# A change to a kernel

A Trainium2 kernel in Tile. Each change is traced through the code before it is run; then its result is given, and at the end why.

## The inputs

From the reference program:

~~~python
D_MODEL = 1024
BATCH = 1
SEQ = 512
DEPTH = 2
GRID_W = 64
CTX_LEN = 256
HEAD_DIM = 64
N_HEADS_A = 8
N_KV_A = 2
N_HEADS_B = 8
N_HEADS_C = 8
N_KV_C = 2
MIX_WIDTH = HEAD_DIM * (N_HEADS_A + N_HEADS_B + N_HEADS_C)
Q_BLOCK = 128
NB_ROWS = 8
NB_COLS = 16
WINDOW = 128
ROPE_THETA = 10000.0
EPS = 1e-6
IN_SIZES = (
    N_HEADS_A * HEAD_DIM, N_KV_A * HEAD_DIM, N_KV_A * HEAD_DIM,
    N_HEADS_B * HEAD_DIM, N_HEADS_B * HEAD_DIM, N_HEADS_B * HEAD_DIM,
    N_HEADS_C * HEAD_DIM, N_KV_C * HEAD_DIM, N_KV_C * HEAD_DIM,
    MIX_WIDTH,
)
IN_WIDTH = sum(IN_SIZES)
kernel_name = "hybrid_parallel_groups_flow_backbone"
_drawn_inputs = setup_inputs
def setup_inputs(seed: int = 0) -> dict:
    key = jax.random.key(seed)
    ks = jax.random.split(key, 14)
    f32 = jnp.float32
    n_rel = (2 * NB_ROWS - 1, 2 * NB_COLS - 1)
    return {
        "x": jax.random.normal(ks[0], (BATCH, SEQ, D_MODEL), f32),
        "c": jax.random.normal(ks[1], (BATCH, D_MODEL), f32),
        "ctx": jax.random.normal(ks[2], (BATCH, CTX_LEN, D_MODEL), f32),
        "c_ctx": jax.random.normal(ks[3], (D_MODEL,), f32),
        "norm_w": 1.0 + 0.05 * jax.random.normal(ks[4], (DEPTH, D_MODEL), f32),
        "ada_w": jax.random.normal(ks[5], (DEPTH, D_MODEL, 3 * D_MODEL), f32) * D_MODEL ** -0.5,
        "ada_b": 0.02 * jax.random.normal(ks[6], (DEPTH, 3 * D_MODEL), f32),
        "w_in": jax.random.normal(ks[7], (DEPTH, D_MODEL, IN_WIDTH), f32) * D_MODEL ** -0.5,
        "w_out": jax.random.normal(ks[8], (DEPTH, MIX_WIDTH, D_MODEL), f32) * MIX_WIDTH ** -0.5,
        "q_norm_a": 1.0 + 0.05 * jax.random.normal(ks[9], (DEPTH, HEAD_DIM), f32),
        "k_norm_a": 1.0 + 0.05 * jax.random.normal(ks[10], (DEPTH, HEAD_DIM), f32),
        "rpb_b": 0.1 * jax.random.normal(ks[11], (DEPTH, N_HEADS_B) + n_rel, f32),
        "sink_c": 0.5 * jax.random.normal(ks[12], (DEPTH, N_HEADS_C), f32),
        "final_norm_w": 1.0 + 0.05 * jax.random.normal(ks[13], (D_MODEL,), f32),
    }
def setup_inputs(seed=0):
    import zlib
    import numpy as np
    out = dict(_drawn_inputs(seed))
    spreads = {}
    factors = {'norm_w': 2.723,
     'ada_b': 2.702,
     'q_norm_a': 8.0,
     'k_norm_a': 8.0,
     'rpb_b': 8.0,
     'sink_c': 64.0}
    for name, (base, spread) in spreads.items():
        noise = np.random.default_rng([zlib.crc32(name.encode()), seed]).standard_normal(out[name].shape)
        drawn = base * np.exp(spread * noise) if base else spread * noise
        out[name] = __import__('jax').numpy.asarray(drawn.astype(out[name].dtype))
    for name, factor in factors.items():
        out[name] = (out[name] * factor).astype(out[name].dtype)
    return out
~~~

## The kernel

This version passes the check below. Parts that the changes do not touch are left out, as marked.

~~~python
from contextlib import ExitStack
import numpy as np
import concourse.bacc as bacc
import concourse.bass as bass
import concourse.tile as tile
from concourse import mybir
from concourse.bass_utils import run_bass_kernel_spmd
from concourse.masks import make_identity
F32 = mybir.dt.float32
F32R = mybir.dt.float32r
BF16 = mybir.dt.bfloat16
AF = mybir.ActivationFunctionType
OP = mybir.AluOpType
AX = mybir.AxisListType
PSUM = bass.MemoryType.PSUM
D = 1024
KT = 8
NT = 512
NCX = 256
NA = NT + NCX
HD = 64
FT = 12
EPS = 1e-6
NEG = -1.0e30
RPB = 8 * 15 * 31
RPAD = 32
FT_ORDER = (4, 5, 6, 7, 0, 8, 1, 9, 2, 10, 3, 11)
PLAN = [(None, [("g", 0), ("b", 0), ("v", 0)], (0, 18)),
# ... lines 29 to 39 left out
KEEP = 3
LATER = (5, 6, 7)
AT_ONCE = (2, 3)
RSPAN = 7 * 31 + 48
CFG = dict(lead=6.0, hp=600, hpf=600, pj=2, T=2, O=1, P=5, qt=5, kt=4, vt=4, gt=3, wh=5, ws=3, pt=3, bm=2, tA=1, OT=1, u=1, tl=1, ab="pj", tR=1, map={}, ada=2, h0=300, h1=1000, a0=9, H=2, hr=0, cp="A", cv="A", w0="D", w1="D", w2=(("D", "D"), ("D", "D")), hb="D", ws_="P")
WT_A_KV, WT_A, WT_BV, WT_BG = 0, 1, 5, 7
WF_BQ, WF_BK, WF_CQ, WF_CK, WF_CV, WF_CG = 0, 4, 8, 12, 13, 14
SM_C, SM_NW, SM_AB, SM_FW = 0, 16, 32, 80
SM_N = 88
BC_QN, BC_KN, BC_SINK = 0, 128, 256
BC_N = 272
EN = dict(qdk="D", q0="D", q1="P", q2="P", q3="P", cqlo="P", cklo="P", ckcp="D", cr0="P", cr1="P", cr2="P", sq="D", spl="DP", fin="P", tab="P")
def body(tc, xT, small, bcast, rpb, adaw, adat, wt, wf, wo, trigA, trigC, mskB, mskC, outT):
    nc = tc.nc
    es = ExitStack()
    const = es.enter_context(tc.tile_pool(name="const", bufs=1))
    wpool = es.enter_context(tc.tile_pool(name="w", bufs=CFG["wh"]))
    hpool = es.enter_context(tc.tile_pool(name="h", bufs=16))
    qkv = es.enter_context(tc.tile_pool(name="qkv", bufs=1))
    dram = es.enter_context(tc.tile_pool(name="dram", bufs=1, space=bass.MemoryType.DRAM))
    ps = es.enter_context(tc.tile_pool(name="ps", bufs=1, space=PSUM))
    ident = const.tile([128, 128], F32)
    make_identity(nc, ident)
    identr = const.tile([128, 128], F32R)
    nc.vector.tensor_copy(identr, ident)
    sm = const.tile([128, SM_N], F32)
    nc.sync.dma_start(sm, small)
    bc = const.tile([128, BC_N], F32)
    nc.sync.dma_start(bc, bass.AP(tensor=bcast.tensor, offset=bcast.offset, ap=[[0, 128], [1, BC_N]]))
    ones = const.tile([128, 2], F32)
    nc.vector.memset(ones, 1.0)
    mhalf = const.tile([128, 8], F32)
    nc.vector.memset(mhalf, -0.5)
    onesw = const.tile([128, 64], F32)
    nc.vector.memset(onesw, 1.0)
    negsink = const.tile([128, 16], F32)
    nc.vector.tensor_scalar(negsink, bc[:, BC_SINK:BC_SINK + 16], -1.0, None, op0=OP.mult)
    def pj():
        return ps.tile([128, 512], F32, name="pj", bufs=CFG["pj"])
    Sbig = ps.tile([128, 1536], F32)
    def psT():
        return ps.tile([128, 512], F32, name="T", bufs=CFG["T"])
    def after(inst, name):
        tc.add_manual_dep(inst.ins, name, mybir.DependencyInfo(mybir.DependencyClass.NoSync,
                                                               mybir.DependencyReason.DATA), reason="bank")
    Obig = ps.tile([128, 512], F32)
    opv = {"half": 0}
    def psO():
        return Obig
    def half_O():
        opv["half"] ^= 1
        return Obig[:, 256 * opv["half"]:256 * opv["half"] + 256]
    silu_c = const.tile([128, KT, 2], F32)
    th_c = const.tile([128, KT, 2], F32)
# ... lines 94 to 97 left out
    modT = {(l, t): const.tile([128, KT, 2], F32, name=f"mod{l}_{t}") for l in range(2) for t in range(3)}
    ADA = [((0, 1, j), (0, 0, j)) for j in range(KT)]
    ADA += [((l, t, j), (l, t, j + 1)) for l, t in ((0, 2), (1, 1)) for j in range(0, KT, 2)]
    DOT_AT = {(1, 0): 0, (1, 2): 8}
    spread = dram.tile([128, 2 * D], F32, name="spread")
    def spread_silu(i, pool):
        T = psT()
        for k in range(4):
            nc.tensor.transpose(T[:, k * 128:(k + 1) * 128],
                                silu_c[:, 4 * (i % 2) + k, i // 2:i // 2 + 1].to_broadcast([128, 128]), ident)
        sb = pool.tile([128, 512], F32, name="spr", bufs=2)
        nc.scalar.activation(sb, T, AF.Copy)
        nc.sync.dma_start(spread[:, i * 512:(i + 1) * 512], sb)
    def aside(to, src):
        i = nc.sync.dma_start(to, src)
        if pace["sp"]:
            after(i, pace["sp"])
    def dot(l, third, j, s, half, w, row, pool):
        m = modT[l, third][:, j, s:s + 1]
        n = row.shape[-1]
        junk = pool.tile([128, n], BF16, name=f"junk{n}", tag="adasb" if pool is wpool else f"junk{n}", bufs=1)
        c = SM_AB + l * 24 + third * 8 + j
        return nc.vector.tensor_tensor_reduce(out=junk, in0=w, in1=row, op0=OP.mult, op1=OP.add, scale=1.0,
                                              scalar=m if half else sm[:, c:c + 1], accum_out=m)
    class Dots:
        def __init__(self):
            self.jobs = [(h, j) for h in range(2) for j in range(KT)]
            self.n = self.at = self.wait = 0
            self.room = [qkv.tile([128, 3, 512], F32, name="dots", tag="vt", bufs=CFG["vt"]) for _ in range(2)]
            self.rows(0)
            for _ in range(3):
                self.load()
        def load(self):
            if self.n < len(self.jobs):
                half, j = self.jobs[self.n]
                aside(self.slot(self.n), adat[DOT_AT[1, 2] + j, :, half * 512:half * 512 + 512])
                self.n += 1
        def rows(self, half):
            aside(self.room[0][:, 0], spread[:, half * 512:half * 512 + 512])
        def slot(self, n):
            n %= 4
            return self.room[n > 0][:, n - 1 if n else 2]
# ... lines 140 to 152 left out
    def ada_load(k, pool, tag, bufs):
        sts = []
        for half in range(2):
            st = pool.tile([128, 4, 256], F32, name="ada", tag=tag, bufs=bufs)
            nc.sync.dma_start(st, adaw[k, half])
            sts.append(st)
        return sts
    def ada(k, sts, bank):
# ... lines 161 to 170 left out
        sb = wpool.tile([128, 256], F32, name="adasb", bufs=1)
# ... lines 172 to 186 left out
    abw = const.tile([128, 2, 2, KT], F32)
# ... lines 188 to 194 left out
    def split(src, shape, room=None):
        hi, lo = room or [wpool.tile([128, 512], F32R, name=n) for n in ("wh", "wl")]
        nc.scalar.activation(hi, src, AF.Copy)
        wlo["n"] += 1
        eng = nc.vector if wlo["by"][wlo["n"] % len(wlo["by"])] == "D" else nc.gpsimd
        eng.tensor_sub(lo, src, hi.bitcast(F32))
        a, b = shape
        return hi.rearrange("p (a b) -> p a b", a=a), lo.rearrange("p (a b) -> p a b", a=a)
    def load_w1(dram_ap, i, shape):
        st = wpool.tile([128, 512], F32, name="ws", bufs=CFG["ws"])
        pace["sp"] = nc.sync.dma_start(st, dram_ap[:, i * 512:(i + 1) * 512]).ins.name
        return split(st, shape)
    def load_w(dram_ap, shape):
        return [load_w1(dram_ap, i, shape) for i in range(2)]
    def load_wf(l, s):
        return load_w(wf[l, s], (4, 128))
    def load_wt(l, s):
        return load_w(wt[l, s, 0], (2, 256)) + load_w(wt[l, s, 1], (2, 256))
    hh, hl = {}, {}
    turn = {}
    def en(kind):
        turn[kind] = turn.get(kind, -1) + 1
        return nc.vector if EN[kind][turn[kind] % len(EN[kind])] == "D" else nc.gpsimd
    def cols(h, c0, n):
        return h[0][:, c0:c0 + n] if c0 < NT else h[1][:, c0 - NT:c0 - NT + n]
    def new_hL():
        t = hpool.tile([128, 64 + NT], F32R, name="hL")
        return t[:, 64:64 + NT], t
    def new_h():
        lat, wide = new_hL()
        return [lat, hpool.tile([128, NCX], F32R, name="hC"), wide]
    def wrap_h(kt):
        for h in (hh, hl):
            t = h[kt][2]
            nc.scalar.activation(t[:, 0:64], t[:, NT:NT + 64].bitcast(F32), AF.Copy)
    def paced(mm, i):
        if i % 3 == 0 and pace["at"]:
            after(mm, pace["at"])
    def off_tile(h, t):
        return h[2][:, t * 128:t * 128 + 128] if t < 4 else cols(h, t * 128, 128)
# ... lines 235 to 237 left out
        for c0, n in ((0, NT), (NT, NCX)):
# ... lines 239 to 253 left out
    behind = {}
    def proj_t(l, s, tiles, bank, done, tok=None):
        tok = tok or (lambda h, t: cols(h, t * 128, 128))
        banks = early.pop(("t", s), None)
# ... lines 258 to 272 left out
    def add_sq(sums, x, kt, n, pool, bank=psO):
        sq = pool.tile([128, NT], F32, name="sq", bufs=3)
# ... lines 275 to 285 left out
    def rstd_rows(pss, n, pool, out):
        k = n // 128
        rstd = pool.tile([128, 4], F32, name="rstd", bufs=3)
        i = nc.vector.tensor_scalar(rstd[:, 0:k], pss[:, 0:2 * k].rearrange("p (t s) -> p t s", s=2)[:, :, 0],
                                    1.0 / D, EPS, op0=OP.mult, op1=OP.add)
        behind["rstd"] = i.ins.name
        i = nc.gpsimd.tensor_tensor(rstd[:, 0:k], rstd[:, 0:k], mhalf[:, 0:k], op=OP.pow)
        behind["pow"] = i.ins.name
        if out is None:
            return rstd
        rstd_across(rstd, n, out)
        return out
    def rstd_across(rstd, n, out):
        return [nc.tensor.transpose(out[:, t * 128:(t + 1) * 128], rstd[:, t:t + 1].to_broadcast([128, 128]), ident)
                for t in range(n // 128)]
    xsrc = {0: [xT[kt * 128:(kt + 1) * 128, :] for kt in range(KT)]}
    SETS = ((0, NT), (NT, NA))
    with tc.tile_pool(name="p0", bufs=1, reuse_waits="tile") as p0:
        xs = {}
        rb = {}
        def load_x(s):
            c0, c1 = SETS[s]
            for kt in range(KT):
                x = p0.tile([128, c1 - c0], F32, name=f"x{s}", bufs=8)
                nc.sync.dma_start(x, xT[kt * 128:(kt + 1) * 128, c0:c1])
                xs[s, kt] = x
        def norm_x(s):
            n = SETS[s][1] - SETS[s][0]
            sums = []
            for kt in range(KT):
                add_sq(sums, xs[s, kt], kt, n, p0, lambda: Obig[:, s * 8:])
            r = p0.tile([128, n], F32, name=f"rb{s}")
            nc.scalar.activation(r, rstd_rows(sums[1], n, p0, Sbig[:, s * 512:s * 512 + n])[:, 0:n], AF.Copy)
            rb[s] = r
        def make_h(kt, s):
            A, B = [modT[0, t][:, kt, s:s + 1] for t in (1, 0)]
            n = SETS[s][1] - SETS[s][0]
            x = xs[s, kt]
            nc.vector.scalar_tensor_tensor(x, x, A, rb[s], op0=OP.mult, op1=OP.mult)
            nc.scalar.activation(hh[kt][s], x, AF.Identity, bias=B)
            if kt % 2 == s:
                nc.vector.scalar_tensor_tensor(hl[kt][s], x, B, hh[kt][s].bitcast(F32), op0=OP.add, op1=OP.subtract)
            else:
                nc.gpsimd.tensor_scalar(x, x, B, None, op0=OP.add)
                nc.gpsimd.tensor_sub(hl[kt][s], x, hh[kt][s].bitcast(F32))
# ... lines 331 to 339 left out
        def part(key, out, a, b, kt, i):
            begin = kt == 0 and key not in opened
            mm = nc.tensor.matmul(out, a, b, start=begin, stop=(kt == KT - 1 and i == 2), skip_group_check=True)
            if begin:
                opened[key] = mm
            elif kt == 0:
                after(mm, opened[key].ins.name)
# ... lines 347 to 374 left out
    def newQ():
        return qkv.tile([128, NA], F32R, name="qt", bufs=CFG["qt"])
    def newK():
        return qkv.tile([128, 2, NA], F32R, name="kt", bufs=CFG["kt"])
    def newV():
        return qkv.tile([128, 6, 2, 2, 64], F32R, name="vt", bufs=CFG["vt"])
    def new_u(j):
        if j in (7, 8):
            t = newK()
            return [[(0, t[:, x])] for x in range(2)]
        if j == 9:
            t = qkv.tile([128, 2, NA], F32R, name="ut", tag="vt", bufs=CFG["vt"])
            return [[(0, t[:, x])] for x in range(2)]
        if j == 10:
            return [[(0, newQ())] for x in range(2)]
        return [[(0, a), (NT, b)] for a, b, _ in (new_h(), new_h())]
    def split_u(t, uf, n, k, end=False):
        for (c0, hi), (_, lo) in zip(*t):
            c1 = min(n, c0 + hi.shape[-1])
            if c0 < n:
                nc.scalar.activation(hi[:, 0:c1 - c0], uf[:, c0:c1], AF.Copy)
                (nc.vector if end else en("spl")).tensor_sub(lo[:, 0:c1 - c0], uf[:, c0:c1], hi[:, 0:c1 - c0].bitcast(F32))
    def reload(l, j, pool):
        n = NT if l else NA
        ft = FT_ORDER[j]
        uf = pool.tile([128, NA], F32, name="uf", tag="gt", bufs=CFG["gt"])
        t = new_u(j)
        nc.sync.dma_start(uf[:, 0:n], udram[l, ft][:, 0:n])
        split_u(t, uf, n, j)
        ua[0][ft], ua[1][ft] = t
    def ucols(t, c0, n):
        b, tile_ = [x for x in t if x[0] <= c0][-1]
        return tile_[:, c0 - b:c0 - b + n]
    def load_wo(l, d, room=None):
        w = {}
        for i in (1, 0, 2):
            st = wpool.tile([128, 512], F32, name="ws", bufs=CFG["ws"])
            pace["sp"] = nc.sync.dma_start(st, wo[l, d, i]).ins.name
            w[i] = split(st, (4, 128), room and room())
        return w
    def out_mm(p, w, ft, c0, n, behind_mm=None):
        wh, wl = w[ft // 4]
        r = ft % 4
        for i, (a, b) in enumerate(((wh, 0), (wh, 1), (wl, 0))):
            mm = nc.tensor.matmul(p[:, 0:n], a[:, r, :], ucols(ua[b][ft], c0, n),
                                  start=(ft == FT_ORDER[0] and i == 0), stop=(ft == FT_ORDER[-1] and i == 2))
            if i == 0 and (behind_mm or pace["at"]):
                after(mm, behind_mm or pace["at"])
# ... lines 423 to 437 left out
    for l in range(2):
        last = l == 1
        with tc.tile_pool(name=f"p1_{l}", bufs=1, reuse_waits="tile") as p1:
            mixers(tc, nc, l, last, p1, ps, const, dict(locals()))
        with tc.tile_pool(name=f"p2_{l}", bufs=1, reuse_waits="tile") as p2:
            gate = modT[l, 2]
            banks = {"n": 0}
            def out_bank():
                banks["n"] += 1
                return out_banks[(banks["n"] + 1) % len(out_banks)]()
            def kept():
                t = p2.tile([128, 2, 512], F32R, name="kept", tag="room", bufs=3 * len(LATER))
                return t[:, 0], t[:, 1]
            def block(d, s, xs, sums, w):
                c0, c1 = SETS[s]
                n = c1 - c0
                xr = p2.tile([128, NT], F32, name="xr", bufs=3)
# ... lines 455 to 463 left out
                x = p2.tile([128, n], F32, name=f"xn{s}", bufs=8)
# ... lines 465 to 467 left out
                if s == 0:
                    xd = dram.tile([128, NT], F32, name=f"x1_{d}")
# ... lines 470 to 473 left out
            def normed(kt, s, y, rb, behind=None):
# ... lines 475 to 481 left out
                for h in (hh, hl):
                    if s:
                        h[kt][1] = hpool.tile([128, n], F32R, name="hC")
                    else:
                        h[kt][0], h[kt][2] = new_hL()
                B = modT[1, 0][:, kt, s:s + 1]
# ... lines 488 to 491 left out
            def scale_out(X, out, fw, c0, n, rb, k):
                e = nc.scalar if c0 else nc.sync
                keep = p2.tile([128, n], F32, name="rbl", bufs=2)
# ... lines 495 to 507 left out
            def finish_result():
                X = p2.tile([128, KT, NT], F32, name="X")
                sums = None
                for d in range(KT):
                    xr = p2.tile([128, NT], F32, name="xr", bufs=3)
# ... lines 513 to 526 left out
                    sq = p2.tile([128, NT], F32, name="sq", bufs=3)
# ... lines 528 to 548 left out
                for g_i, (c0, n, bank, b2) in enumerate(parts):
# ... lines 550 to 557 left out
                    sq = p2.tile([128, n], F32, name=f"sqp{g_i}")
# ... lines 559 to 576 left out
            def dot_begin():
                for s in range(2):
                    rows.append(p2.tile([128, D], F32, name="row", tag="room", bufs=3 * len(LATER)))
                    aside(rows[s], spread[:, s * D:(s + 1) * D])
                dot_load(0)
                dot_load(1)
            def dot_load(j):
                if j < KT:
                    dw[j] = p2.tile([128, D], F32, name="dw", tag="room", bufs=3 * len(LATER))
                    aside(dw[j], adat[DOT_AT[1, 0] + j])
            def dot_step(j):
                if j < KT:
                    for s in range(2):
                        dot(1, 0, j, s, 0, dw[j], rows[s], p2)
                    dot_load(j + 2)
            dn = {"n": 0}
            def dot_next():
                dot_step(dn["n"])
                dn["n"] += 1
            def factors(s):
                n = SETS[s][1] - SETS[s][0]
                rb = rstd_rows(sums[s][1], n, p2, psT())
                if s == 0:
                    keep = p2.tile([128, NT], F32, name="rbl")
                    nc.scalar.activation(keep, rb, AF.Copy)
                    rb = keep
                made[s] = [(xs[s][d], rb) for d in range(KT)]
            held = {}
            ws_ = {}
            def load_next(d):
                if d < KT and d not in heads:
                    ws_[d] = load_wo(l, d, kept if d in LATER else None)
            n_dots = {(2, 0): 1, (2, 1): 1, (3, 0): 1, (3, 1): 2, (4, 0): 3}
            def out_block(d, s, w):
                block(d, s, xs[s], sums[s], w)
                for _ in range(n_dots.get((d, s), 0)):
                    dot_next()
# ... lines 614 to 634 left out
def mixers(tc, nc, l, last, p1, ps, const, env):
# ... lines 636 to 644 left out
    def slot(name, dt=F32):
        tag = CFG["map"].get(name, name)
        return p1.tile([128, NA], dt, name=name, tag=tag, bufs=CFG[tag])
    newQ, newK, newV = [g_[k] for k in ("newQ", "newK", "newV")]
    def newG():
        return slot("gt")
    turns = {}
    def copy(out, src, kind):
        n = turns[kind] = turns.get(kind, -1) + 1
        if CFG[kind][n % len(CFG[kind])] == "A":
            nc.scalar.activation(out, src, AF.Copy)
        else:
            nc.vector.tensor_copy(out, src)
    tabs = {}
    def tables_a(l, j):
        base = slot("P").rearrange("p (c t f) -> p c t f", c=2, f=64)
        nc.sync.dma_start(base, trigA)
        nw = p1.tile([128, 64], F32, name="nw", bufs=1)
        off = (BC_QN, BC_KN)[j]
        nc.vector.tensor_scalar(nw, bc[:, off + l * 64:off + l * 64 + 64], 0.125 if j == 0 else 1.0, None,
                                op0=OP.mult)
        for c in range(2):
            t = tabs["qk"[j], c] = p1.tile([128, 6, 64], F32, name=f"tab{j}{c}", tag=f"tab{c}" if j else f"tabq{c}", bufs=1)
            en("tab").tensor_mul(t, base[:, c], nw[:, None, :].to_broadcast([128, 6, 64]))
    def rope_a(p, t2, j, e):
        src = p[:, :, 0:128].rearrange("p t (h f) -> p t h f", h=2)
        if e is nc.gpsimd:
            qs = p1.tile([128, 4, 64], F32, name="qs", bufs=2)
            nc.scalar.activation(qs.rearrange("p (t h) f -> p t h f", t=2), src, AF.Copy)
            src = qs.rearrange("p (t h) f -> p t h f", t=2)
        sq = p1.tile([128, 4, 64], F32, name="tA", bufs=CFG["tA"])
        t1 = p1.tile([128, 4, 64], F32, name="tC", bufs=1)
        t2_ = p1.tile([128, 4, 64], F32, name="tB", bufs=CFG["tA"])
# ... lines 678 to 685 left out
        ss = p1.tile([128, 4], F32, name="ssA", bufs=2)
# ... lines 687 to 693 left out
    def a_kv(bank):
        kd = [newK() for _ in range(2)]
        V = newV()
        def done(p, t2):
# ... lines 698 to 701 left out
            for t in range(2):
                qd = p1.tile([128, 2, 2, 2, 64], F32R, name="qd", bufs=2)
# ... lines 704 to 706 left out
                T = psT()
# ... lines 708 to 711 left out
                for h in range(2):
                    nc.scalar.activation(kd[h][:, :, (t2 + t) * 128:(t2 + t + 1) * 128],
                                         T[:, h * 256:(h + 1) * 256].rearrange("p (x c) -> p x c", x=2), AF.Copy)
        yield from proj_t(l, WT_A_KV, 6, bank, done)
        return kd, V
    def v_copy(V, src, t2):
        src = src.rearrange("p t (h f) -> p t h f", h=2)
        hi = V[:, t2:t2 + 2, :, 0, :]
        copy(hi, src, "cv")
        nc.vector.tensor_sub(V[:, t2:t2 + 2, :, 1, :], src, hi.bitcast(F32))
    def g_silu(G, p, t2, off=128):
        src = p[:, :, off:off + 128]
        th = p1.tile([128, 2, 128], F32, name="th", bufs=1)
        nc.scalar.activation(th, src, AF.Tanh, scale=0.5)
        nc.vector.scalar_tensor_tensor(G[:, t2 * 128:(t2 + 2) * 128].rearrange("p (t c) -> p t c", t=2), th, 1.0,
                                       src, op0=OP.add, op1=OP.mult)
    def a_pair(i, bank):
        Q = [newQ() for _ in range(2)]
        G = newG()
        def done(p, t2):
# ... lines 732 to 734 left out
            g_silu(G, p, t2)
            t1 = next(r)
            qd = p1.tile([128, 4, 128], F32R, name="qd", bufs=2)
            nc.scalar.activation(qd[:, :, 0:64], t1, AF.Copy)
            e.tensor_sub(qd[:, :, 64:128], t1, qd[:, :, 0:64].bitcast(F32))
            T = psT()
            for t in range(2):
                for h in range(2):
                    nc.tensor.transpose(T[:, (2 * h + t) * 128:(2 * h + t + 1) * 128].bitcast(F32R),
                                        qd[:, 2 * t + h], identr)
            for h in range(2):
                nc.scalar.activation(Q[h][:, t2 * 128:(t2 + 2) * 128], T[:, h * 256:(h + 1) * 256], AF.Copy)
        yield from proj_t(l, WT_A + i, nq, bank, done)
        return Q, G
    def b_qk(i, bank):
        Q = [newQ() for _ in range(2)]
        def done_q(p, c0, n):
            for h in range(2):
                o, x = 64 * h, 64 * (1 - h)
                nc.scalar.activation(Q[h][o:o + 64, c0:c0 + n], p[o:o + 64], AF.Copy, scale=0.125)
                nc.vector.scalar_tensor_tensor(Q[h][x:x + 64, c0:c0 + n], p[o:o + 64], 0.125,
                                               Q[h][o:o + 64, c0:c0 + n].bitcast(F32),
                                               op0=OP.mult, op1=OP.subtract)
        yield from proj_f(l, WF_BQ + i, need_cq, bank, done_q)
        K = [newK() for _ in range(2)]
        def done_k(p, c0, n):
            for h in range(2):
                o, x = 64 * h, 64 * (1 - h)
                k = K[h]
                nc.scalar.activation(k[o:o + 64, 0, c0:c0 + n], p[o:o + 64], AF.Copy)
                nc.vector.tensor_sub(k[o:o + 64, 1, c0:c0 + n], p[o:o + 64], k[o:o + 64, 0, c0:c0 + n].bitcast(F32))
                nc.vector.tensor_copy(k[x:x + 64, :, c0:c0 + n], k[o:o + 64, :, c0:c0 + n].bitcast(F32))
        yield from proj_f(l, WF_BK + i, True, bank, done_k)
        return Q, K
    def b_v(m, bank):
        V = [newV() for _ in range(2)]
        def done(p, t2):
            for x in range(2):
                v_copy(V[x], p[:, :, x * 128:x * 128 + 128], t2)
        yield from proj_t(l, WT_BV + m, 6, bank, done, g_["off_tile"])
        return V
    def b_g(m, bank):
        G = [newG() for _ in range(2)]
        def done(p, t2):
            for x in range(2):
                g_silu(G[x], p, t2, x * 128)
        yield from proj_t(l, WT_BG + m, nq, bank, done)
        return G
    def tables_c():
        for c in range(2):
            t = p1.tile([128, NT], F32, name=f"tabx{c}", tag=f"tab{c}", bufs=1)
            nc.sync.dma_start(t, trigC[c])
            tabs["C", c] = t
    def rowmajor(ap):
        return ap.rearrange("p (r c) -> p c r", r=8)
    def colmajor(ap):
        return ap.rearrange("p (c r) -> p c r", r=8)
    def rope_c(s, scale, need_ctx, bank):
        q = p1.tile([128, NT], F32, name="tA", bufs=CFG["tA"])
        r = slot("tR")
        def done(p, c0, n):
            if c0:
                nc.scalar.activation(r[:, NT:NA], p, AF.Copy, scale=scale)
            else:
                nc.scalar.activation(rowmajor(q), colmajor(p), AF.Copy, scale=scale)
        yield from proj_f(l, s, need_ctx, bank, done)
        sw = p1.tile([128, NT], F32, name="tB", bufs=CFG["tA"])
# ... lines 802 to 807 left out
    def c_q(i, bank):
        r = yield from rope_c(WF_CQ + i, 0.125, need_cq, bank)
        Q = [newQ() for _ in range(2)]
        for h in range(2):
            o, x = 64 * h, 64 * (1 - h)
            nc.scalar.activation(Q[h][o:o + 64, 0:ncol], r[o:o + 64, 0:ncol], AF.Copy)
            en("cqlo").tensor_sub(Q[h][x:x + 64, 0:ncol], r[o:o + 64, 0:ncol], Q[h][o:o + 64, 0:ncol].bitcast(F32))
        return Q
    def c_kv(bank):
        r = yield from rope_c(WF_CK, 1.0, True, bank)
        K = [newK() for _ in range(2)]
# ... lines 819 to 825 left out
        def done(p, c0, n):
            if c0:
                nc.scalar.activation(v[:, NT:NA], p, AF.Copy)
            else:
                nc.scalar.activation(rowmajor(v[:, 0:NT]), colmajor(p), AF.Copy)
        yield from proj_f(l, WF_CV, True, bank, done)
        V = newV()
        for t2 in range(0, 6, 2):
            T = psT()
# ... lines 835 to 838 left out
    def c_g(i, bank):
        G = p1.tile([128, NA], F32, name="gc", tag="bm", bufs=CFG["bm"])
        def done(p, c0, n):
            th = p1.tile([128, NT], F32, name="th", bufs=1)
            nc.scalar.activation(th[:, 0:n], p, AF.Tanh, scale=0.5)
            nc.vector.scalar_tensor_tensor(G[:, c0:c0 + n], th[:, 0:n], 1.0, p, op0=OP.add, op1=OP.mult)
        yield from proj_f(l, WF_CG + i, need_cq, bank, done)
        return G
    def c_pair(i, bank):
        Q = yield from c_q(i, bank)
        G = yield from c_g(i, bank)
        return Q, G
    def newP():
        return slot("P")
    def pt_copy(T, n):
        hi = p1.tile([128, 512], F32R, name="pth", bufs=CFG["pt"])
        lo = p1.tile([128, 512], F32R, name="ptl", bufs=CFG["pt"])
        copy(hi[:, 0:n], T[:, 0:n], "cp")
        i = nc.vector.tensor_sub(lo[:, 0:n], T[:, 0:n], hi[:, 0:n].bitcast(F32))
        pace["dve"] = i.ins.name
        return hi, lo
    def mul(*args, **kw):
        m = nc.tensor.matmul(*args, **kw)
        pace["pe"] = m.ins.name
        return m
    def turn(*args, **kw):
        m = nc.tensor.transpose(*args, **kw)
        pace["pe"] = m.ins.name
        return m
    def pv(O, v, pt, o, c0, n, first, final):
        for x in range(2):
            a = mul(O if c0 is None else O[:, c0:c0 + n], v, pt[x][:, o:o + n], start=first and x == 0,
                                 stop=final and x == 1, skip_group_check=True)
            if first and x == 0 and "last" in opv:
                after(a, opv["last"])
            if final and x == 1:
                opv["last"] = a.ins.name
    def o_out(O, OT, h, c0, n):
        tmp = p1.tile([64, 512], F32, name="otmp", bufs=1)
        nc.scalar.activation(tmp[:, 0:n], O[64:128, 0:n], AF.Copy)
        nc.vector.tensor_add(OT[64 * h:64 * h + 64, c0:c0 + n], O[0:64, 0:n], tmp[:, 0:n])
    third = {"n": 2}
    def sbank():
        k = third["n"] = (third["n"] + 1) % 3
        return Sbig[:, k * 512:(k + 1) * 512]
    class Unit:
        def __init__(self, c, h, K, v, sink=None, bm=None, tiles=()):
            self.c, self.h, self.Q, self.K, self.v, self.sink, self.bm, self.tiles = \
                c, h, c["Q"][h], K, v, sink, bm, tiles
        def stat(self, name, i, n=1):
            if name not in self.c:
                self.c[name] = p1.tile([128, 12], F32, name=name, bufs=2)
            return self.c[name][:, self.h * 6 + i:self.h * 6 + i + n]
        def OT(self):
            if "OT" not in self.c:
                self.c["OT"] = slot("OT")
            return self.c["OT"]
    def ahead(steps):
        late = None
        for turns, sums, t in steps:
            pt = turns()
            yield t
            if late:
                late[0](late[1])
                yield late[2]
            late = sums, pt, t
        late[0](late[1])
        yield late[2]
    class CtxUnit(Unit):
        def scores(self):
            S = Sbig[:, 0:512]
            for t in range(2):
                for x in range(2):
                    mul(S[:, t * 256:(t + 1) * 256], self.Q[:, NT + t * 128:NT + (t + 1) * 128],
                                     self.K[:, x, NT:NA], start=(t == 0 and x == 0), stop=(x == 1),
                                     skip_group_check=True)
            nm = self.stat("negm", 4, 2)
            nc.vector.tensor_reduce(nm, S[:, 0:512].rearrange("p (t c) -> p t c", t=2), axis=AX.X, op=OP.max,
                                    negate=True)
            if self.sink is not None:
                nc.vector.tensor_scalar(nm, nm, self.sink, None, op0=OP.min)
            self.P = newP()
            for t in range(2):
                nc.scalar.activation(self.P[:, t * 256:(t + 1) * 256], S[:, t * 256:(t + 1) * 256], AF.Exp,
                                     bias=self.stat("negm", 4 + t), accum_out=self.stat("sums", 4 + t))
            yield 0.45
        def values(self):
            T = psT()
            for kb in range(2):
                for t in range(2):
                    turn(T[:, (2 * kb + t) * 128:(2 * kb + t + 1) * 128],
                                        self.P[:, t * 256 + kb * 128:t * 256 + (kb + 1) * 128], ident)
            pt = pt_copy(T, 512)
            yield 0.45
            O = half_O()
            for kb in range(2):
                pv(O, self.v(4 + kb), pt, kb * 256, 0, 256, kb == 0, kb == 1)
            o_out(O, self.OT(), self.h, NT, NCX)
            yield 0.45
    class GlobalUnit(Unit):
        def scores(self):
            self.P = []
            for i in self.tiles:
                cx, loc = ((512, 0), (768, 1024))[i % 2]
                for c0, c1, o in ((NT, NA, cx), (0, NT, loc)):
                    for x in range(2):
                        mul(Sbig[:, o:o + c1 - c0], self.Q[:, i * 128:(i + 1) * 128],
                                         self.K[:, x, c0:c1], start=(x == 0), stop=(x == 1), skip_group_check=True)
                yield 0.65
            for i in self.tiles:
                S = Sbig[:, 768 * (i % 2):768 * (i % 2) + 768]
                nm = self.stat("negm", i)
                nc.vector.tensor_reduce(nm, S, axis=AX.X, op=OP.max, negate=True)
                P = newP()
                nc.scalar.activation(P, S, AF.Exp, bias=nm, accum_out=self.stat("sums", i))
                self.P.append(P)
                yield 0
        def values(self):
            O = half_O()
            def turns(k2):
                T = psT()
                for k in range(2):
                    for j in range(2):
                        o = ((k2 + k + 2) % 6 if j else k2 + k) * 128
                        turn(T[:, (2 * k + j) * 128:(2 * k + j + 1) * 128], self.P[j][:, o:o + 128], ident)
                return pt_copy(T, 512)
            def sums(k2, pt):
                for k in range(2):
                    pv(O, self.v(k2 + k), pt, k * 256, 0, 256, k2 + k == 0, k2 + k == 5)
            yield from ahead([(lambda k2=k2: turns(k2), lambda pt, k2=k2: sums(k2, pt), 0.45) for k2 in range(0, 6, 2)])
            o_out(O, self.OT(), self.h, self.tiles[0] * 128, 256)
    KS = [(0, 1), (0, 1, 2), (1, 2, 3), (2, 3)]
    class BandUnit(Unit):
        def scores(self):
            self.P, self.pos = {}, {}
            place = {1: (128, 128, 512), 2: (768, 1024, 768), 0: (0, 0, 256), 3: (1024, 1280, 1024)}
            for pair in ((1, 2), (0, 3)):
                for i in pair:
                    ks = KS[i]
                    nl = 128 * len(ks)
                    s0, loc, cx = place[i]
                    q = self.Q[:, i * 128:(i + 1) * 128]
                    for x in range(2):
                        mul(Sbig[:, cx:cx + 256], q, self.K[:, x, NT:NA],
                                         start=(x == 0), stop=(x == 1), skip_group_check=True)
                        mul(Sbig[:, loc:loc + nl], q, self.K[:, x, ks[0] * 128:ks[0] * 128 + nl],
                                         start=(x == 0 and nl > 256), stop=(x == 1), skip_group_check=True)
                    yield (nl + 256) * 2 / 2400
                for i in pair:
                    ks = KS[i]
                    s0, loc, cx = place[i]
                    n = 128 * len(ks) + 256
                    nm = self.stat("negm", i)
                    P = newP()
                    nc.vector.tensor_tensor_reduce(out=P[:, 0:n], in0=Sbig[:, s0:s0 + n], in1=self.bm()(i),
                                                   op0=OP.add, op1=OP.min, scale=-1.0,
                                                   scalar=self.sink if self.sink is not None else 3.0e38, accum_out=nm)
                    nc.scalar.activation(P[:, 0:n], P[:, 0:n], AF.Exp, bias=nm, scale=-1.0,
                                         accum_out=self.stat("sums", i))
                    self.P[i] = P
                    d = {kb: loc - s0 + 128 * j for j, kb in enumerate(ks)}
                    d[4], d[5] = cx - s0, cx - s0 + 128
                    self.pos[i] = d
                    yield 0
        def values(self):
            O = psO()
            for n, kb in enumerate((4, 5, 0, 1, 2, 3)):
                qs = [i for i in range(4) if kb in self.pos[i]]
                T = psT()
                for j, i in enumerate(qs):
                    o = self.pos[i][kb]
                    turn(T[:, j * 128:(j + 1) * 128], self.P[i][:, o:o + 128], ident)
                k = len(qs) * 128
                pt = pt_copy(T, k)
                yield k / 1200
                pv(O, self.v(kb), pt, 0, qs[0] * 128, k, n == 0, n == 5)
                yield k / 1200
            o_out(O, self.OT(), self.h, 0, NT)
    class NearUnit(Unit):
        PLAN = {1: (64, 0, 0, 256, {1: 0, 2: 128, 4: 256, 5: 384}),
# ... lines 1019 to 1021 left out
        def scores(self):
            self.P = {}
            for i in (1, 2, 0, 3):
                k0, p0, loc, cx, _ = self.PLAN[i]
                nl = min(256, NT - k0, 128 * i + 192)
                S = sbank()
                q = self.Q[:, i * 128:(i + 1) * 128]
                for x in range(2):
                    a = mul(S[:, cx:cx + 256], q, self.K[:, x, NT:NA], start=(x == 0), stop=(x == 1),
                                         skip_group_check=True)
                    b = mul(S[:, loc:loc + nl], q, self.K[:, x, k0:k0 + nl], start=False,
                                         stop=(x == 1), skip_group_check=True)
                    if x == 0:
                        after(b, a.ins.name)
                yield (nl + 256) * 2 / 2400
                n = nl + 256
                nm = self.stat("negm", i)
                P = newP()
                if n < 512:
                    z = 0 if p0 else n
                    nc.gpsimd.memset(P[:, z:z + 64], 0.0)
                nc.vector.tensor_tensor_reduce(out=P[:, p0:p0 + n], in0=S[:, 0:n], in1=self.bm()(i), op0=OP.add,
                                               op1=OP.min, scale=-1.0, scalar=3.0e38, accum_out=nm)
                nc.scalar.activation(P[:, p0:p0 + n], P[:, p0:p0 + n], AF.Exp, bias=nm, scale=-1.0,
                                     accum_out=self.stat("sums", i))
                self.P[i] = P
                yield 0
        def values(self):
            O = psO()
            for n, kb in enumerate((4, 5, 1, 2, 3, 0)):
                qs = [i for i in range(4) if kb in self.PLAN[i][4]]
                T = psT()
                for j, i in enumerate(qs):
                    o = self.PLAN[i][4][kb]
                    turn(T[:, j * 128:(j + 1) * 128], self.P[i][:, o:o + 128], ident)
                k = len(qs) * 128
                pt = pt_copy(T, k)
                yield k / 1200
                out = O[:, qs[0] * 128:qs[0] * 128 + k] if kb else O.rearrange("p (t c) -> p t c", t=4)[:, 0:4:3]
                pv(out, self.v(kb), pt, 0, None, k, n == 0, n == 5)
                yield k / 1200
            o_out(O, self.OT(), self.h, 0, NT)
    def units(kind, i, Q, K, V, G, extra):
        c = dict(kind=kind, i=i, Q=Q, G=G)
        out = []
        for h in range(2):
            if kind == "B":
                vh, k, sink = h, K[h], None
                box = []
                def bm(h=h, box=box):
                    if not box:
                        box.append(extra(2 * i + h))
                    return box[0]
            else:
                vh = i // 2
                k = K[vh]
                j = l * 8 + 2 * i + h
                sink = negsink[:, j:j + 1] if kind == "C" else None
                bm = (lambda: extra)
            v = lambda kb, vh=vh: V[:, kb, vh].rearrange("p x f -> p (x f)")
            if kind == "A":
                out += [GlobalUnit(c, h, k, v, tiles=t) for t in ((0, 1), (2, 3))]
            else:
                out.append((NearUnit if kind == "B" else BandUnit)(c, h, k, v, sink, bm))
            if not last:
                out.append(CtxUnit(c, h, k, v, sink))
        return c, out
    def finish(c, end=False):
        kind, i, G, OT, sums, negm = [c[k] for k in ("kind", "i", "G", "OT", "sums", "negm")]
        if callable(G):
            G = G()
        if kind == "C":
            ex = p1.tile([128, 12], F32, name="ex", bufs=2)
            for h in range(2):
                j = BC_SINK + l * 8 + 2 * i + h
                nc.scalar.activation(ex[:, h * 6:h * 6 + nq], negm[:, h * 6:h * 6 + nq], AF.Exp, bias=bc[:, j:j + 1])
                nc.vector.tensor_add(sums[:, h * 6:h * 6 + nq], sums[:, h * 6:h * 6 + nq], ex[:, h * 6:h * 6 + nq])
        rec = p1.tile([128, 2, 6], F32, name="rec", bufs=2)
        nc.vector.reciprocal(rec[:, :, 0:nq], sums.rearrange("p (h t) -> p h t", h=2)[:, :, 0:nq])
        if kind == "C":
            R = slot("tR")
        else:
            R = G
        R = R.rearrange("p (t h f) -> p t h f", h=2, f=64)
        u = slot("u")
        ft = {"A": 0, "B": 4, "C": 8}[kind] + i
        if end:
            nc.vector.tensor_copy(R[:, 0:nq], rec[:, :, 0:nq].rearrange("p h t -> p t h")[:, :, :, None]
# ... lines 1110 to 1114 left out
        for c0, n in ((0, 4), (4, nq - 4)):
            if not n:
                continue
            T = psT()
# ... lines 1119 to 1136 left out
        else:
            d = dram.tile([128, NA], F32, name=f"u{l}_{ft}")
# ... lines 1139 to 1141 left out
    def chain(gens):
        for g in gens:
            yield from g
    def attend(pair):
        if pair is not None:
            c, us = pair
            for n, un in enumerate(us):
                sc = un.scores()
                yield from zipped(chain(pend), sc)
                pend.clear()
                pend.append(un.values())
            pend.append(finish(c, c["kind"] == "C" and c["i"] == 3))
# ... lines 1154 to 1196 left out
    def bias_b():
        def make(h):
            w = p1.tile([128, RSPAN], F32, name="wr", bufs=1)
# ... lines 1200 to 1202 left out
            BM = p1.tile([128, 1152], F32, name="bm", bufs=CFG["bm"])
            nc.sync.dma_start(BM, mskB)
            def fill(o, n, col):
                src = bass.AP(tensor=w.tensor, offset=w.offset + 264 - col, ap=[w.ap[0], [-1, n // 8], [-31, 8]])
                b = BM[:, o:o + n].rearrange("p (c r) -> p c r", r=8)
                nc.gpsimd.tensor_add(b, src, b)
# ... lines 1209 to 1211 left out
            def bm(i):
                return BM[:, (0, 448, 448, 704)[i]:(448, 960, 960, 1152)[i]]
            return bm
        return make
    def bias_c():
        m = p1.tile([128, 896], F32, name="msk", tag="bm", bufs=CFG["bm"])
        nc.sync.dma_start(m, mskC)
        def bm(i):
            return m[:, (384, 256, 0, 0)[i]:(896, 896, 640, 512)[i]]
        return bm
    ada_jobs = list(range(KT, len(ADA))) if l == 0 else []
    ada_next = []
    def ada_pre():
        if ada_jobs:
            job = ada_jobs.pop(0)
            ada_next.append((job, ada_load(job, g_["qkv"], "vt", CFG["vt"])))
    dots = []
    def one_piece():
        if last:
            if not dots:
                dots.append(g_["Dots"]())
            dots[0].step()
        elif ada_next:
            job, sts = ada_next.pop(0)
            ada(job, sts, pj)
            ada_pre()
# ... lines 1238 to 1253 left out
    TA = {"A": 16.5, "B": 12.5, "C": 12.5, None: 1.0}
    TC = 0.0 if last else 2.7
# ... lines 1256 to 1260 left out
    def any_bank():
        k = free["n"]
        free["n"] = (k + 1) % (7 if last else 4)
        return psT() if k < 2 else pj() if k < 4 else Sbig[:, (k - 4) * 512:(k - 3) * 512]
# ... lines 1265 to 1269 left out
    def work(items, bank):
        for k, i in items:
            made[k, i] = yield from make[k](i, bank)
# ... lines 1273 to 1275 left out
    for pair, items, n_ada in PLAN:
        if pair is None and not last:
            items = items[1:] + items[:1]
        if pair is not None:
            kind, i = pair
            if kind == "B":
                Q, K = made["b", i]
                prev = units("B", i, Q, K, made["v", i // 2][i % 2], lambda i=i: made["g", i // 2][i % 2], bmb)
            else:
                Q, G = made[kind.lower(), i]
                K, V = made[kind.lower() + "kv", 0]
# ... lines 1287 to 1297 left out
    Q, G = made["c", 3]
    K, V = made["ckv", 0]
    prev = units("C", 3, Q, K, V, G, bmc)
    def rest():
        yield from attend(prev)
        yield from chain(pend)
    def urgent(gen):
        while True:
            with tc.high_priority(offset=CFG["hr"]):
                try:
                    x = next(gen)
                except StopIteration:
                    return
            yield x
# ... lines 1312 to 1329 left out
    def trig(rows, cols):
        ang = np.concatenate([rows[:, None].astype(f32) * freq, cols[:, None].astype(f32) * freq], -1).astype(f32)
        return np.cos(ang).astype(f32), np.sin(ang).astype(f32)
# ... lines 1333 to 1347 left out
    def mb(qt, k0, k1):
        qc = 16 * qt + p // 8
        cs = np.clip(qc - 8, 0, 48)
        kc = np.arange(k0, k1) // 8
        ok = (kc[None] >= cs[:, None]) & (kc[None] < cs[:, None] + 16)
        return np.where(ok, 0, NEG).astype(f32)
# ... lines 1354 to 1356 left out
def kernel(x, c, ctx, c_ctx, norm_w, ada_w, ada_b, w_in, w_out, q_norm_a, k_norm_a, rpb_b, sink_c, final_norm_w):
# ... lines 1358 to 1387 left out
    ins = dict(xT=xT, small=small, bcast=bcast, rpb=rpb, adaw=adaw, adat=adat, wt=wt, wf=wf, wo=wo, trigA=tA, trigC=tC,
               mskB=mB, mskC=mC)
    ins = {k: np.ascontiguousarray(v) for k, v in ins.items()}
    nc = bacc.Bacc("TRN2", target_bir_lowering=False, num_devices=1, dynamic_dma_scratch_size=256)
    aps = [nc.dram_tensor(f"{n}_dram", a.shape, mybir.dt.from_np(a.dtype), kind="ExternalInput").ap()
           for n, a in ins.items()]
    out = nc.dram_tensor("out_0_dram", (D, NT), F32, kind="ExternalOutput").ap()
# ... lines 1395 to 1400 left out
~~~

## The check

Each version is built for the chip and then run in the instruction-level simulator with its race detector on. The run must end, and the outputs must be finite and agree with the reference within bounds. A version can fail by a data race, a semaphore race, a deadlock, NaN or inf, wrong values, a read of memory that it has not written, or a refusal by the build. The simulator fills memory that was never written with NaN and refuses most reads of bytes that still belong to an earlier tile. Tile gives a tile its slot at its first write; tiles of one tag take their slots in the order in which the code first writes them, while other ready work may be reordered; a deadlock over slots is found when the kernel is built. The race detector takes semaphore waits and drains, with what follows from them, as order. Queue order serves between TensorE's matmuls and transposes, except in the row-tile case below; on another engine it does not order a compute instruction's write after an earlier compute instruction's read, whatever the distance. It also counts as data races, when nothing orders them, two engines on one PSUM bank and 32-partition quadrant, reads included; two matmuls from different row tiles of one tiling mode into one bank and quadrant; and two Pool instructions in which different Q7 cores both read or both write the same 16 partitions, the cores being counted from each operand's start partition. A wait on an engine's compute instruction covers its earlier compute instructions. Most reads of SBUF or PSUM bytes last written under another tensor's name are refused, padding included.

## Change 1, to the kernel above

~~~diff
--- before.py
+++ after.py
@@ -735,8 +735,11 @@
             g_silu(G, p, t2)
             t1 = next(r)
             qd = p1.tile([128, 4, 128], F32R, name="qd", bufs=2)
-            nc.scalar.activation(qd[:, :, 0:64], t1, AF.Copy)
-            e.tensor_sub(qd[:, :, 64:128], t1, qd[:, :, 0:64].bitcast(F32))
+            blocks = qd.rearrange("p a f -> p (a f)").rearrange("p (t b f) -> p t b f", t=2, b=4)
+            hi, lo = blocks[:, :, 0:4:3], blocks[:, :, 1:3]
+            src = t1.rearrange("p (t h) f -> p t h f", t=2)
+            nc.scalar.activation(hi, src, AF.Copy)
+            e.tensor_sub(lo, src, hi.bitcast(F32))
             T = psT()
             for t in range(2):
                 for h in range(2):
@@ -877,6 +880,12 @@
         tmp = p1.tile([64, 512], F32, name="otmp", bufs=1)
         nc.scalar.activation(tmp[:, 0:n], O[64:128, 0:n], AF.Copy)
         nc.vector.tensor_add(OT[64 * h:64 * h + 64, c0:c0 + n], O[0:64, 0:n], tmp[:, 0:n])
+    def o_both(O, OT, c0):
+        tmp = p1.tile([64, 512], F32, name="otmp", bufs=1)
+        nc.scalar.activation(tmp[:, 0:256], O[64:128, 0:256], AF.Copy)
+        for h in range(2):
+            nc.vector.tensor_add(OT[64 * h:64 * h + 64, c0:c0 + 128], O[0:64, h * 128:h * 128 + 128],
+                                 tmp[:, h * 128:h * 128 + 128])
     third = {"n": 2}
     def sbank():
         k = third["n"] = (third["n"] + 1) % 3
@@ -885,10 +894,11 @@
         def __init__(self, c, h, K, v, sink=None, bm=None, tiles=()):
             self.c, self.h, self.Q, self.K, self.v, self.sink, self.bm, self.tiles = \
                 c, h, c["Q"][h], K, v, sink, bm, tiles
-        def stat(self, name, i, n=1):
+        def stat(self, name, i, n=1, h=None):
             if name not in self.c:
                 self.c[name] = p1.tile([128, 12], F32, name=name, bufs=2)
-            return self.c[name][:, self.h * 6 + i:self.h * 6 + i + n]
+            a = (self.h if h is None else h) * 6 + i
+            return self.c[name][:, a:a + n]
         def OT(self):
             if "OT" not in self.c:
                 self.c["OT"] = slot("OT")
@@ -937,20 +947,33 @@
             yield 0.45
     class GlobalUnit(Unit):
         def scores(self):
+            i = self.tiles[0]
+            Q = [q[:, i * 128:(i + 1) * 128] for q in self.c["Q"]]
+            places = ((0, 0, NT, 0), (0, NT, NA, 512), (1, NT, NA, 768), (1, 0, NT, 1024))
+            whole = []
+            for h, c0, c1, o in places:
+                whole.append(mul(Sbig[:, o:o + c1 - c0], Q[h], self.K[:, 0, c0:c1], start=(o != 768), stop=False,
+                                 skip_group_check=True))
+                if o == 768:
+                    after(whole[2], whole[1].ins.name)
+                yield (c1 - c0) / 2400
+            last = None
+            for h, c0, o in ((0, 0, 0), (1, NT, 768), (0, 256, 256), (1, 0, 1024), (0, NT, 512), (1, 256, 1280)):
+                r = slice(64 * h, 64 * h + 64)
+                with tc.high_priority(offset=200):
+                    m = mul(Sbig[:, o:o + 256], Q[h][r], self.K[r, 1, c0:c0 + 256], start=False, stop=True,
+                            skip_group_check=True)
+                for w in whole[2:] if last is None else (last,):
+                    after(m, w.ins.name)
+                last = m
+            yield 0.33
             self.P = []
-            for i in self.tiles:
-                cx, loc = ((512, 0), (768, 1024))[i % 2]
-                for c0, c1, o in ((NT, NA, cx), (0, NT, loc)):
-                    for x in range(2):
-                        mul(Sbig[:, o:o + c1 - c0], self.Q[:, i * 128:(i + 1) * 128],
-                                         self.K[:, x, c0:c1], start=(x == 0), stop=(x == 1), skip_group_check=True)
-                yield 0.65
-            for i in self.tiles:
-                S = Sbig[:, 768 * (i % 2):768 * (i % 2) + 768]
-                nm = self.stat("negm", i)
+            for h in range(2):
+                S = Sbig[:, 768 * h:768 * h + 768]
+                nm = self.stat("negm", i, h=h)
                 nc.vector.tensor_reduce(nm, S, axis=AX.X, op=OP.max, negate=True)
                 P = newP()
-                nc.scalar.activation(P, S, AF.Exp, bias=nm, accum_out=self.stat("sums", i))
+                nc.scalar.activation(P, S, AF.Exp, bias=nm, accum_out=self.stat("sums", i, h=h))
                 self.P.append(P)
                 yield 0
         def values(self):
@@ -958,15 +981,15 @@
             def turns(k2):
                 T = psT()
                 for k in range(2):
-                    for j in range(2):
-                        o = ((k2 + k + 2) % 6 if j else k2 + k) * 128
-                        turn(T[:, (2 * k + j) * 128:(2 * k + j + 1) * 128], self.P[j][:, o:o + 128], ident)
+                    for h in range(2):
+                        o = ((k2 + k + 2) % 6 if h else k2 + k) * 128
+                        turn(T[:, (2 * k + h) * 128:(2 * k + h + 1) * 128], self.P[h][:, o:o + 128], ident)
                 return pt_copy(T, 512)
             def sums(k2, pt):
                 for k in range(2):
                     pv(O, self.v(k2 + k), pt, k * 256, 0, 256, k2 + k == 0, k2 + k == 5)
             yield from ahead([(lambda k2=k2: turns(k2), lambda pt, k2=k2: sums(k2, pt), 0.45) for k2 in range(0, 6, 2)])
-            o_out(O, self.OT(), self.h, self.tiles[0] * 128, 256)
+            o_both(O, self.OT(), self.tiles[0] * 128)
     KS = [(0, 1), (0, 1, 2), (1, 2, 3), (2, 3)]
     class BandUnit(Unit):
         def scores(self):
@@ -1064,6 +1087,9 @@
     def units(kind, i, Q, K, V, G, extra):
         c = dict(kind=kind, i=i, Q=Q, G=G)
         out = []
+        if kind == "A":
+            v = lambda kb: V[:, kb, i // 2].rearrange("p x f -> p (x f)")
+            out += [GlobalUnit(c, 0, K[i // 2], v, tiles=(t,)) for t in range(4)]
         for h in range(2):
             if kind == "B":
                 vh, k, sink = h, K[h], None
@@ -1079,9 +1105,7 @@
                 sink = negsink[:, j:j + 1] if kind == "C" else None
                 bm = (lambda: extra)
             v = lambda kb, vh=vh: V[:, kb, vh].rearrange("p x f -> p (x f)")
-            if kind == "A":
-                out += [GlobalUnit(c, h, k, v, tiles=t) for t in ((0, 1), (2, 3))]
-            else:
+            if kind != "A":
                 out.append((NearUnit if kind == "B" else BandUnit)(c, h, k, v, sink, bm))
             if not last:
                 out.append(CtxUnit(c, h, k, v, sink))
~~~

### Trace

**Step 1. The hunks, in order.**
- `a_pair.done`: `qd` `[128, 4, 128]` F32R is viewed as `[128, 2, 4, 64]`. `hi` takes blocks 0 and 3, `lo` blocks 1 and 2.
- `o_both`: new. It uses the tag `otmp` (bufs=1), reads `O` (half of `Obig`) and writes `OT`.
- `stat`: takes an optional head index for the `negm` and `sums` columns.
- `GlobalUnit.scores`: one query tile, both heads. Four 128-row matmuls and six 64-row matmuls go into `Sbig`, with manual `after` edges.
- `values`: `j` is renamed `h`, and `o_both` replaces `o_out`.
- `units`: four `GlobalUnit`s for kind A come before the per-head loop; the per-head ones are removed.

**Step 2. Layout of `qd`.** Per `t` there are 256 elements: block 0 = hi of h0, block 1 = lo of h0, block 2 = lo of h1, block 3 = hi of h1. The transpose reads `qd[:, 2 * t + h]`. For h=0 that is [hi, lo] and for h=1 it is [lo, hi]. So `Q[0]` holds hi on partitions 0–63 and `Q[1]` holds hi on partitions 64–127. All four blocks are written before the transposes. Both views have shape `[128, 2, 2, 64]`, the same as `src`, and the steps stay inside the row. The `yield` that gives `t1` is in omitted lines of `rope_a`; its printed tile `t1` is `[128, 4, 64]`, and the old copy into `qd[:, :, 0:64]` implies the same.

**Step 3. Does the swap change the product?** The lines of `a_kv` that fill its `qd` are left out. The printed `done_k` of `b_qk` copies `k[o:o + 64, :]` to the other half, so each K plane is duplicated there. For A, the old product `Q.T @ K[:, x]` with Q = [hi; lo] gives (hi+lo)·K_x only with the same duplication. With it, swapping the halves changes nothing for x=0, nor for `CtxUnit`, which uses all 128 rows. For x=1 the new code uses `Q[h][r]` with `r = slice(64 * h, 64 * h + 64)`, which is the hi half for both heads by step 2. Only the lo·lo term is dropped, a product of two rounding residues. No value fault is shown here.

**Step 4. Banks of `Sbig`.** A bank holds 512 fp32, so the 1536 columns are three banks: S0 = 0–511, S1 = 512–1023, S2 = 1024–1535. The `whole` matmuls:
- o=0: 512 columns, S0, `start=True`.
- o=512: 256 columns, S1, `start=True`.
- o=768: 256 columns, S1, `start=False`.
- o=1024: 512 columns, S2, `start=True`.

The Trainium skill, "PSUM — Partial Sum Buffer", states that a first matmul clears the written-bits of the whole bank, and that a later one without the flag overwrites where bits are clear. So o=768 overwrites, provided it follows o=512. `after(whole[2], whole[1].ins.name)` gives that order, and both use the full array, so queue order serves. This is sound.

**Step 5. Do the six half matmuls accumulate in the right place?** With NT=512:

| m | h | K columns | o | bank | operand rows |
|---|---|---|---|---|---|
| 1 | 0 | 0–255 | 0 | S0 | 0–63 |
| 2 | 1 | 512–767 | 768 | S1 | 64–127 |
| 3 | 0 | 256–511 | 256 | S0 | 0–63 |
| 4 | 1 | 0–255 | 1024 | S2 | 64–127 |
| 5 | 0 | 512–767 | 512 | S1 | 0–63 |
| 6 | 1 | 256–511 | 1280 | S2 | 64–127 |

Each matches the columns of its `whole` matmul. m1 follows `whole[2:]`, and the rest follow `last`. `whole[0]` and m1 overlap in bytes, which is a tracked write after write. Accumulation is in order and the bits are set.

**Step 6. Row tiles and banks.** The Trainium skill, "TensorE: Matmul & The Clock Gate", states that the row tile comes from the start partition of the operands, and that matmuls on distinct row groups run concurrently. Here h=0 sits at row 0 and h=1 at row 64, both 64 rows by 128 columns, so they are two row tiles of one tiling mode. The output covers all 128 partitions, so all four quadrants are written.

Is any bank written from both row tiles? S0 is written only by h=0 (m1, m3) and S2 only by h=1 (m4, m6). S1 is written by m2 (rows 64–127, columns 768–1023) and by m5 (rows 0–63, columns 512–767).

What orders m2 and m5? `after` builds `DependencyClass.NoSync`, which fixes the queue order and adds no semaphore wait. Their columns are disjoint, so no byte dependency joins them. Two TensorE instructions on one bank of a tensor get queue order only from Tile.

Can m3 and m4, which stand between them, supply the order? m3 is on m5's row tile, but the link from m2 to m3 is itself across row tiles and unsynchronised. m4 is on m2's row tile, and the link from m4 to m5 crosses row tiles in the same way. Every path from m2 to m5 has a crossing without a wait.

Can another engine supply a wait? The `tensor_reduce` on `Sbig[:, 0:768]` needs m5, so it comes afterwards. m5's operands were already read by `whole[1]` and m3, or come from the same producers. A wait that m5 might carry for a producer of K says nothing about m2 having finished.

The check states that queue order does not serve across row tiles and counts such a pair on one bank and quadrant as a data race. The PSUM page agrees: such writes into one bank raised a collision on trn2. m2 against m5 is that pair, in the first `GlobalUnit` and in each later one.

**Step 7. Softmax and transposes.** For h=0, S is 0–767 (latent, then context), so key block kb is at kb·128. For h=1, S is 768–1535 (context, then latent). `(kb + 2) % 6` maps kb 0 to offset 256, kb 3 to 640, kb 4 to 0 and kb 5 to 128, which is right. Stat columns are h·6+i for i in 0–3; `CtxUnit` fills 4 and 5. Two `newP()` per unit, as before.

**Step 8. `values` and `o_both`.** Both heads of pair i share kv head `i // 2`, so one `v` serves. The lambda `v = lambda kb: V[:, kb, i // 2]` is passed by object before the name is rebound, and `i` is fixed per call. Columns 0–127 of `O` are head 0 and 128–255 head 1. `tmp[:, 0:256]` is written before both reads. Each `tensor_add` has one PSUM input and one SBUF input, which VectorE allows, and it waits for the ScalarE copy through `tmp`. Over four units `OT` columns 0–511 are filled on both halves.

**Step 9. Build.** F32R operands at start partition 64 are aligned row tiles, with both operands on the same rows. Whether the builder accepts a 64-row F32R matmul the Trainium skill does not say. No pool grows. `weave` and `zipped` are left out, so the changed yields are not traced.

**Step 10. Weighing.** Layout, flags, indices and first writes hold. The one fault that follows from printed lines is step 6: bank S1 is written from row tile 64 by m2 and from row tile 0 by m5, with only NoSync edges between them, on every schedule. The forecast is a build that succeeds and a data race on the middle bank of `Sbig` in the first A unit of layer 0. A pass would need a semaphore wait between m2 and m5 that no printed line creates.

Verdict before the run: it fails with a data race (chance of passing: 17 in 100).

### Result

The version failed with a data race.

~~~text
PsumBankConflict: PSUM bank conflict (core 0): PE WRITE(Sbig_91) and the earlier PE WRITE(Sbig_91) both use PSUM bank 1, partitions 0-31, and nothing orders them: the earlier instruction is PE instruction #1861 and engine PE is only synchronized with PE instructions through #1840. PSUM collision: two Tensor Engine matmuls from different row tiles (stationary operands at SBUF partitions 64 and 0, tiling mode 64x128) write the same PSUM bank quadrant (partitions 0-127 and 0-127) without ordering. The PE array runs different row tiles of one tiling mode concurrently; on trn2 this is NRT error 1004 (PSUM_COLLISION) at 4 or more fp32 columns per matmul and silently wrong sums at 1-2 columns.
Prior Instruction I-3502 :  PE Matmult out=[dt.float32@Sbig_91_set+768:[[1536, 128], [1, 256]]] in=[dt.float32r@kt_2660_set+99584:[[1536, 64], [1, 256]], dt.float32r@qt_3083_set+49152:[[768, 64], [1, 128]]] start_tensor_calc=False stop_tensor_calc=True tile_size=(64, 128) tile_position=(64, 0) 
Current Instruction I-3505 :  PE Matmult out=[dt.float32@Sbig_91_set+512:[[1536, 128], [1, 256]]] in=[dt.float32r@kt_2660_set+1280:[[1536, 64], [1, 256]], dt.float32r@qt_3082_set:[[768, 64], [1, 128]]] start_tensor_calc=False stop_tensor_calc=True tile_size=(64, 128) tile_position=(0, 0) 
~~~

## Trying a fix

Step 6 found it: I-3502 (`Sbig` column 768, tile position 64) is m2 and I-3505 (column 512, position 0) is m5, both in bank 1. A repair must remove one row tile there; giving m2 all 128 rows does so, leaving five half matmuls.

~~~diff
--- before.py
+++ after.py
@@ -960,5 +960,5 @@
             last = None
             for h, c0, o in ((0, 0, 0), (1, NT, 768), (0, 256, 256), (1, 0, 1024), (0, NT, 512), (1, 256, 1280)):
-                r = slice(64 * h, 64 * h + 64)
+                r = slice(0, 128) if o == 768 else slice(64 * h, 64 * h + 64)
                 with tc.high_priority(offset=200):
                     m = mul(Sbig[:, o:o + 256], Q[h][r], self.K[r, 1, c0:c0 + 256], start=False, stop=True,
~~~

Bank 1 now gets full-array matmuls and then m5 from row 0, so no two row tiles of the 64-row mode meet there; banks 0 and 2 keep one row tile each. A half matmul behind a full one already stood in this run without a report. The full product needs `K` plane 1 duplicated, as the old code did. The remaining risk is a fault after this point in `values` or in layer 1, hidden until now. Chance of passing: 83 in 100.

The patched version passed the check.

The pass confirms the cause: with m2 on all 128 rows, no bank meets two row tiles of the 64-row mode. The pair itself is gone, so the patch cures the fault without added order; it was not run on a chip. Given up is the 64-row form of head 1's context product. "A repair must remove one row tile there" is too strong: a semaphore wait between m2 and m5 would also serve. Duplicated `K` halves were a guess at left-out lines.

## Why change 1 failed

The rule is in the check and on the PSUM page cited in step 6: two matmuls from different row tiles of one tiling mode into one bank and quadrant need synchronisation, whatever their columns. Before the change every score product of `GlobalUnit` used all 128 rows, where queue order serves.

On a chip such a pair raises the PSUM collision error when the writes overlap in time; whether two matmuls in between prevent the overlap is open (not run).

The trace in hindsight. Step 6 decided it, from the bank table of step 5.

Step 3 assumed duplicated K halves in left-out lines of `a_kv`, and step 2 took the shape of `t1` without seeing the `yield` in `rope_a`. The patched version keeps the `qd` layout and the `self.K[r, 1, c0:c0 + 256]` reads, with `r` widened for one of them, and its pass supports both. Step 9's doubt about 64-row F32R matmuls is settled for the build and the simulator: `tile_size=(64, 128)` ran. Of step 10's "first A unit of layer 0", the Q offset 49152 = 64·768 confirms query tile 0; the layer is likely, not named.

To carry over. When a change puts matmuls on different row tiles of one tiling mode, list each matmul's row tile, PSUM bank and output quadrants, and check that no bank and quadrant is written from two row tiles unless semaphore waits or drains order the writes. Disjoint columns and `NoSync` edges do not supply that order.
